# Synchronisation in the last stage's post-norm loop on the scalar engine

A Trainium2 kernel in raw Bass, reviewed for correctness before it was run.

## The reference

~~~python
import jax, jax.numpy as jnp
from jax import lax
import numpy as np
D_MODEL = 1024
BATCH = 1
SEQ = 2048
DEPTH = 2
DEC_BATCH = 1
DEC_SEQ = 64
PAST_LEN = 1024
CHUNK = 64
N_MIXERS = 2
E_A = D_MODEL
CONV_W = 31
CONV_STATE = CONV_W - 1
E_B = 2 * D_MODEL
H_B = 8
DH_B = E_B // H_B
SGU_CHUNK = 128
EPS = 1e-6
N_A = (DEPTH + 1) // 2
N_B = DEPTH // 2
kernel_name = "chunk_causal_conformer_gmlp_hybrid_step"
def rmsnorm(x, g):
    xf = x.astype(jnp.float32)
    y = xf * lax.rsqrt(jnp.mean(xf * xf, axis=-1, keepdims=True) + EPS)
    return (y * g.astype(jnp.float32)).astype(x.dtype)
def layernorm(x, g, b):
    xf = x.astype(jnp.float32)
    mu = jnp.mean(xf, axis=-1, keepdims=True)
    xc = xf - mu
    var = jnp.mean(xc * xc, axis=-1, keepdims=True)
    return (xc * lax.rsqrt(var + EPS) * g.astype(jnp.float32) + b.astype(jnp.float32)).astype(x.dtype)
def causal_dwconv(x_pad, w, b):
    out = lax.conv_general_dilated(
        x_pad, w[:, None, :].astype(x_pad.dtype), window_strides=(1,), padding='VALID',
        dimension_numbers=('NWC', 'WIO', 'NWC'), feature_group_count=x_pad.shape[-1])
    return out + b.astype(out.dtype)
def conv_mixer(h, hist, w_in, conv_w, conv_b, ln_g, ln_b, w_out):
    p = h @ w_in
    a, g_glu, z = jnp.split(p, 3, axis=-1)
    c = a * jax.nn.sigmoid(g_glu)
    c_pad = jnp.concatenate([hist.astype(c.dtype), c], axis=1)
    y = causal_dwconv(c_pad, conv_w, conv_b)
    y = jax.nn.silu(layernorm(y, ln_g, ln_b)) * jax.nn.silu(z)
    return y @ w_out, c_pad[:, -CONV_STATE:]
def block_causal_mask(n):
    cid = jnp.arange(n) // CHUNK
    return cid[None, :] <= cid[:, None]
def sgu_mixer(h, chunk_len, w_in, ln_g, ln_b, w_s, s_bias, w_out):
    B, T, _ = h.shape
    p = h @ w_in
    uv = jax.nn.gelu(p[..., :2 * E_B], approximate=False)
    z = p[..., 2 * E_B:]
    u, v = jnp.split(uv, 2, axis=-1)
    v = layernorm(v, ln_g, ln_b)
    nc = T // chunk_len
    u5 = u.reshape(B, nc, chunk_len, H_B, DH_B)
    v5 = v.reshape(B, nc, chunk_len, H_B, DH_B)
    ws = jnp.where(block_causal_mask(chunk_len)[None], w_s[:, :chunk_len, :chunk_len], 0).astype(v.dtype)
    mixed = jnp.einsum('gij,bcjgd->bcigd', ws, v5)
    mixed = mixed + jnp.transpose(s_bias[:, :chunk_len]).astype(v.dtype)[None, None, :, :, None]
    s = (u5 * mixed).reshape(B, T, E_B) * jax.nn.silu(z)
    return s @ w_out, v
def setup_inputs(seed: int = 0) -> dict:
    key = jax.random.key(seed)
    ks = jax.random.split(key, 20)
    f32 = jnp.float32
    n = jax.random.normal
    return {
        "x_prompt": n(ks[0], (BATCH, SEQ, D_MODEL), f32),
        "x_sample": n(ks[1], (DEC_BATCH, DEC_SEQ, D_MODEL), f32),
        "state_conv": n(ks[2], (N_A, DEC_BATCH, CONV_STATE, E_A), f32) * 0.5,
        "pre_norm_g": 1.0 + 0.02 * n(ks[3], (DEPTH, D_MODEL), f32),
        "post_norm_g": 1.0 + 0.02 * n(ks[4], (DEPTH, D_MODEL), f32),
        "a_w_in": n(ks[5], (N_A, D_MODEL, 3 * E_A), f32) * D_MODEL ** -0.5,
        "a_conv_w": n(ks[6], (N_A, CONV_W, E_A), f32) * CONV_W ** -0.5,
        "a_conv_b": 0.02 * n(ks[7], (N_A, E_A), f32),
        "a_ln_g": 1.0 + 0.02 * n(ks[8], (N_A, E_A), f32),
        "a_ln_b": 0.02 * n(ks[9], (N_A, E_A), f32),
        "a_w_out": n(ks[10], (N_A, E_A, D_MODEL), f32) * E_A ** -0.5,
        "b_w_in": n(ks[11], (N_B, D_MODEL, 3 * E_B), f32) * D_MODEL ** -0.5,
        "b_ln_g": 1.0 + 0.02 * n(ks[12], (N_B, E_B), f32),
        "b_ln_b": 0.02 * n(ks[13], (N_B, E_B), f32),
        "b_w_s": n(ks[14], (N_B, H_B, SGU_CHUNK, SGU_CHUNK), f32) * SGU_CHUNK ** -0.5,
        "b_s_bias": 1.0 + 0.02 * n(ks[15], (N_B, H_B, SGU_CHUNK), f32),
        "b_w_out": n(ks[16], (N_B, E_B, D_MODEL), f32) * E_B ** -0.5,
    }
def reference(x_prompt, x_sample, state_conv, pre_norm_g, post_norm_g,
              a_w_in, a_conv_w, a_conv_b, a_ln_g, a_ln_b, a_w_out,
              b_w_in, b_ln_g, b_ln_b, b_w_s, b_s_bias, b_w_out):
    xp, xs = x_prompt, x_sample
    conv_p, conv_s, v_s = [], [], []
    dec_len = xs.shape[1]
    for i in range(DEPTH):
        j = i // N_MIXERS
        hp = rmsnorm(xp, pre_norm_g[i])
        hs = rmsnorm(xs, pre_norm_g[i])
        if i % N_MIXERS == 0:
            zero_hist = jnp.zeros((xp.shape[0], CONV_STATE, E_A), xp.dtype)
            op, cp = conv_mixer(hp, zero_hist, a_w_in[j], a_conv_w[j], a_conv_b[j],
                                a_ln_g[j], a_ln_b[j], a_w_out[j])
            os_, cs = conv_mixer(hs, state_conv[j], a_w_in[j], a_conv_w[j], a_conv_b[j],
                                 a_ln_g[j], a_ln_b[j], a_w_out[j])
            conv_p.append(cp)
            conv_s.append(cs)
        else:
            op, _ = sgu_mixer(hp, SGU_CHUNK, b_w_in[j], b_ln_g[j], b_ln_b[j],
                              b_w_s[j], b_s_bias[j], b_w_out[j])
            os_, vs = sgu_mixer(hs, dec_len, b_w_in[j], b_ln_g[j], b_ln_b[j],
                                b_w_s[j], b_s_bias[j], b_w_out[j])
            v_s.append(vs)
        xp = xp + rmsnorm(op, post_norm_g[i])
        xs = xs + rmsnorm(os_, post_norm_g[i])
    new_conv_prompt = jnp.stack(conv_p)
    new_conv_sample = jnp.stack(conv_s)
    new_sgu_v_sample = jnp.stack(v_s)
    return (xp, xs, new_conv_prompt, new_conv_sample, new_sgu_v_sample)
_drawn_inputs = setup_inputs
def setup_inputs(seed=0):
    import zlib
    import numpy as np
    out = dict(_drawn_inputs(seed))
    spreads = {}
    factors = {'post_norm_g': 2.692,
     'a_ln_g': 2.868,
     'a_ln_b': 3.126,
     'b_ln_g': 2.904,
     'b_ln_b': 2.776,
     'b_s_bias': 6.014}
    for name, (base, spread) in spreads.items():
        noise = np.random.default_rng([zlib.crc32(name.encode()), seed]).standard_normal(out[name].shape)
        drawn = base * np.exp(spread * noise) if base else spread * noise
        out[name] = __import__('jax').numpy.asarray(drawn.astype(out[name].dtype))
    for name, factor in factors.items():
        out[name] = (out[name] * factor).astype(out[name].dtype)
    return out
~~~

## The kernel before

This version failed with a data race:

~~~text
RaceCondition: Single-core race (core 0)
WRITE(t7b_171) without proper synchronization with prior op WRITE(t7b_171) which is Activation instruction #758, but this WRITE is only synchronized with Activation instructions through #757.
Prior Instruction I-3387 : ACT Activation wait:S[b_main]>=1 out=[dt.float32@t7b_171_set:[[1024, 128], [1, 1024]], dt.float32@ss7_62_set:[[2, 128], [1, 1]]] in=[dt.float32@PS_set:[[4096, 128], [1, 1024]], 0, 0.03125, 0] func=ActivationFunctionType.Square  update:S[b_sq]++1
Current Instruction I-3392 : ACT Activation wait:S[b_main]>=2 out=[dt.float32@t7b_171_set:[[1024, 128], [1, 1024]], dt.float32@ss7_62_set+1:[[2, 128], [1, 1]]] in=[dt.float32@PS_set+1024:[[4096, 128], [1, 1024]], 0, 0.03125, 0] func=ActivationFunctionType.Square  update:S[b_sq]++1
~~~

Parts that the change does not touch are left out, as marked.

~~~python
from contextlib import ExitStack
import concourse.bass as bass
from concourse import mybir
P = 128
D = 1024
EA = 1024
EB = 2048
N_PROMPT, N_SAMPLE = 2048, 64
NT = N_PROMPT + N_SAMPLE
TAPS = 31
HIST = TAPS - 1
GROUPS = 8
KD = D // P
KB = EB // P
JA = EA // P
NTILES = 17
PADDED = HIST + N_PROMPT + HIST + N_SAMPLE
EPS = 1e-6
ORG = (0, 1024)
WIDTH = (1024, 1088)
TILES = (range(0, 8), range(8, 17))
CHUNKS = (((0, 512), (512, 512)), ((0, 364), (364, 364), (728, 360)))
NCH = (2, 3)
UNITS_A = 3 * JA
CONV_W = (1024, 1024 + HIST + N_SAMPLE)
NBLK = 2 * JA
VW = 512
NQ = EB // VW
P_CONVB, P_LNG, P_LNB, P_BG, P_BB = 0, 8, 16, 24, 40
NPAR = 56
# ... lines 31 to 46 left out
def build(nc, x, wa_in, wa_out, wb_v, wb_uz, wb_out, hist, conv_w, chan_par, pre_g, post_g, b_gb, ws_t, s_bias,
# ... lines 48 to 50 left out
    ALU = mybir.AluOpType
    ACT = mybir.ActivationFunctionType
    c_d = nc.dram_tensor("c_scratch", [JA, P, PADDED], fp32).ap()
    y_d = nc.dram_tensor("y_scratch", [NTILES, P, KD, P], fp32).ap()
    zs_d = nc.dram_tensor("silu_z_scratch", [NTILES, P, KD, P], fp32).ap()
    x1_d = nc.dram_tensor("x1_scratch", [NT, D], fp32).ap()
    v_d = nc.dram_tensor("v_scratch", [NT, EB], fp32).ap()
    s_d = nc.dram_tensor("s_scratch", [NTILES, P, KB, P], fp32).ap()
    ctx = ExitStack()
    with ctx:
# ... lines 61 to 73 left out
        def sem(name):
            return ctx.enter_context(nc.semaphore(name))
# ... lines 76 to 206 left out
        PS = ctx.enter_context(nc.psum_tensor("PS", [P, 8, 512], fp32))
# ... lines 208 to 246 left out
        b_ldx = [sem(f"b_ldx{i}") for i in range(3)]
        b_sh, b_sl, b_main, b_sq, b_eps, b_r2, b_pm, b_post = (sem(f"b_{n}") for n in
            ("sh", "sl", "main", "sq", "eps", "r2", "pm", "post"))
        b_st = [sem(f"b_st{i}") for i in range(3)]
# ... lines 251 to 274 left out
        A_BANKS = 6
# ... lines 276 to 307 left out
        V_TILES = tuple(NQ * len(TILES[h]) for h in range(2))
        V_DONE = (V_TILES[0], V_TILES[0] + V_TILES[1])
# ... lines 310 to 548 left out
        def _(pool):
# ... lines 550 to 659 left out
            for t in range(NTILES):
                pool.wait_ge(b_sq, t + 1)
                rsqrt(ss7[:, t % 2:t % 2 + 1], r27[:, t % 2:t % 2 + 1], rows(t), b_eps, b_r2, t + 1)
                pool.wait_ge(b_post, t + 1)
                nc.gpsimd.dma_start(rows_of(y_out, t), x7[t % 3][0:rows(t), :]).then_inc(b_st[t % 3], 16)
            pool.wait_ge(out_conv, 32)
            pool.wait_ge(u_vst, 16 * KB)
            for s in range(3):
                pool.wait_ge(b_st[s], 16 * len(range(s, NTILES, 3)))
        @block.scalar
        def _(act):
            def square_mean(out, src, acc_out, done):
                nc.scalar.activation(out, src, ACT.Square, scale=D ** -0.5, accum_out=acc_out).then_inc(done, 1)
            def n1_square(t):
                act.wait_ge(n1_ld[x_slot(t)], 16 * x_use(t))
                if t >= 2:
                    act.wait_ge(n1_tr, t - 1)
                n, s = rows(t), t % 2
                square_mean(xn[s][0:n, :], xt[x_slot(t)][0:n, :], ss1[0:n, s:s + 1], n1_sq)
            def n1_high(t):
                act.wait_ge(n1_tr, t + 1)
                b = 4 if t < 8 and t % 2 else 6
                src = banks(b).rearrange("p (k n) -> p k n", k=KD)[:, :, 0:rows(t)]
                nc.scalar.activation(in_half(HAh[half_of(t)], t), src, ACT.Copy).then_inc(n1_hi, 1)
            def a_high(n):
                act.wait_ge(a_raw[n % 3], 16 * (n // 3 + 1))
                nc.scalar.activation(kp(Wh[n % 3]), kp(raw[n % 3]), ACT.Copy).then_inc(a_hi, 1)
            def a_chunk(n, c):
                h, j, m = unit_a(n)
                c0, w = CHUNKS[h][c]
                p = a_pos[n, c]
                if m == 0:
                    act.wait_ge(a_mm, p + 1)
                    if c == 0 and n >= 3:
                        act.wait_ge(a_cst, c_stored(JA * h + j - 1))
                    nc.scalar.activation(cs[:, c0:c0 + w], PS[:, p % A_BANKS, 0:w], ACT.Sigmoid).then_inc(a_sig, 1)
                if m == 2:
                    act.wait_ge(a_mm, p + 1)
                    if c == 0 and n >= 3:
                        act.wait_ge(a_zst, c_stored(JA * h + j - 1))
                    nc.scalar.activation(zc[:, c0:c0 + w], PS[:, p % A_BANKS, 0:w], ACT.Silu).then_inc(a_zs, 1)
                if c == (1 if n < 3 else 0):
                    if 3 <= n + 2 < 2 * UNITS_A:
                        a_high(n + 2)
                    if 26 <= n < 26 + KD:
                        wo_high(0, n - 26)
                if 0 <= p - 2 < 9:
                    n1_high(6 + p)
                    if 7 + p < NTILES:
                        n1_square(7 + p)
            def wo_high(h, k):
                act.wait_ge(*wo_arrived(h, k))
                nc.scalar.activation(Woh[:, k, :], rawo[:, k, :], ACT.Copy).then_inc(wo_hi, 1)
            def o_silu(t):
                y = ob[half_of(t)].yb[y_slot(t)]
                act.wait_ge(o_nrm, t + 1)
                for k in range(KD):
                    b = y[:, k, 0:rows(t)]
                    last = nc.scalar.activation(b, b, ACT.Silu, scale=par[:, P_LNG + k:P_LNG + k + 1],
                                                bias=par[:, P_LNB + k:P_LNB + k + 1])
                last.then_inc(o_sil, 1)
            def o_square(t):
                h, n, s = half_of(t), rows(t), t % 2
                act.wait_ge(o_main, t + 1)
                if t >= TILES[h][0] + 2:
                    act.wait_ge(n2_tr, t - 1)
                if t == 0:
                    act.wait_ge(a_cst, c_stored(NBLK - 1))
                    act.wait_ge(a_zst, c_stored(NBLK - 1))
                if t == 8:
                    act.wait_ge(u_sst, 16 * KB)
                square_mean(ob[h].xn[s][0:n, :], banks(2 * s)[0:n, :], ss3[0:n, s:s + 1], o_sq)
            def n2_square(t):
                h, n, s = half_of(t), rows(t), t % 2
                act.wait_ge(o_post, t + 1)
                square_mean(ob[h].xn[s][0:n, :], ob[h].x1[s][0:n, :], ss2[0:n, s:s + 1], n2_sq)
            def o_high(t):
                o, n, s = ob[half_of(t)], rows(t), t % 2
                act.wait_ge(o_sz, t + 1)
                if t >= TILES[half_of(t)][0] + 2:
                    act.wait_ge(o_main, t - 1)
                nc.scalar.activation(o.sh[s][:, :, 0:n], o.zb[s][:, :, 0:n], ACT.Copy).then_inc(o_sh, 1)
            def n2_high(t):
                act.wait_ge(n2_tr, t + 1)
                src = banks(4).rearrange("p (k n) -> p k n", k=KD)[:, :, 0:rows(t)]
                nc.scalar.activation(in_half(HBh[half_of(t)], t), src, ACT.Copy).then_inc(n2_hi, 1)
            def o_step(h, i):
                first, n = TILES[h][0], len(TILES[h])
                if 0 <= i - 1 < n:
                    o_square(first + i - 1)
                    n2_square(first + i - 1)
                if 0 <= i + 1 < n:
                    o_high(first + i + 1)
                if 0 <= i - 2 < n:
                    n2_high(first + i - 2)
                if 0 <= i + 2 < n:
                    o_silu(first + i + 2)
                if i == n - 1:
                    for k in range(3):
                        v_high(h, 0, k)
            def v_high(h, q, k):
                s = NQ * h + q
                act.wait_ge(*v_arrived(h, q, k))
                nc.scalar.activation(Vh[s % 2][:, k, :], rawv[s % 2][:, k, :], ACT.Copy).then_inc(v_hi, 1)
            def u_high(n):
                act.wait_ge(u_raw[n % 3], 16 * (n // 3 + 1))
                nc.scalar.activation(kp(Uh[n % 3]), kp(rawu[n % 3]), ACT.Copy).then_inc(u_hi, 1)
            def v_stage(h):
                first, n = TILES[h][0], len(TILES[h])
                last = first + n - 1
                o_square(last)
                for k in range(3, 5):
                    v_high(h, 0, k)
                n2_square(last)
                n2_high(last - 1)
                for k in range(5, 7):
                    v_high(h, 0, k)
                n2_high(last)
                v_high(h, 0, 7)
                for q in range(NQ):
                    for i in range(n):
                        if q + 1 < NQ and i < KD:
                            v_high(h, q + 1, i)
                        if q + 1 == NQ and i in (2, 4):
                            u_high(2 * KB * h + i // 2 - 1)
                        u, m = v_index(h, q, i), rows(first + i)
                        act.wait_ge(v_mm, u + 1)
                        if h == 1 and u == V_DONE[0]:
                            act.wait_ge(u_sst, 16 * KB)
                        if u >= 5:
                            act.wait_ge(v_bn, u - 4)
                            act.wait_ge(v_st[u % 5], 16 * (u // 5))
                        nc.scalar.activation(vb[u % 5][0:m, :], PS[0:m, v_bank(h, q, i), :], ACT.Gelu).then_inc(v_gel, 1)
            def u_stage(h):
                for j in range(KB):
                    for m in range(2):
                        n = 2 * (KB * h + j) + m
                        to = (gu[h], sz)[m]
                        for c, (c0, w) in enumerate(CHUNKS[h]):
                            p = u_first[n] + c
                            act.wait_ge(u_mm, p + 1)
                            if c == 0 and j >= 1:
                                act.wait_ge((u_mu, u_mz)[m], KB * h + j)
                            if c == 0 and j == 0 and m == 1:
                                act.wait_ge(v_bn, V_DONE[h])
                                for s, v in enumerate(v_stored(h)):
                                    act.wait_ge(v_st[s], v)
                            nc.scalar.activation(to[:, c0:c0 + w], PS[:, u_bank(h, p), 0:w], (ACT.Gelu, ACT.Silu)[m])\
                                .then_inc((u_gel, u_silu)[m], 1)
                            if c == 0 and 2 * j + m + 2 < 2 * KB:
                                u_high(n + 2)
                            if h == 0 and c == 0 and (j, m) == (KB - 1, 1):
                                o_high(8)
                            if c == 0 and 11 <= j < 15:
                                k = 2 * (j - 11) + m
                                if h == 0:
                                    wo_high(1, k)
                                else:
                                    b_high(k)
                    if h == 0 and j >= KB - 2:
                        o_silu(j - 6)
            def b_high(k):
                act.wait_ge(*wb_arrived(k))
                nc.scalar.activation(Wbh[k // 8][:, k % 8, :], rawb[k // 8][:, k % 8, :], ACT.Copy).then_inc(b_hi, 1)
            def s_high(t):
                act.wait_ge(b_lds[t % 3], 16 * (t // 3 + 1))
                if t >= 3:
                    act.wait_ge(b_main, t - 2)
                nc.scalar.activation(s7h[t % 3][:, :, 0:rows(t)], st7[t % 3][:, :, 0:rows(t)], ACT.Copy).then_inc(b_sh, 1)
            n1_square(0)
            n1_square(1)
            for t in range(8):
                n1_high(t)
                if t in (1, 3, 5):
                    a_high(t // 2)
                if t + 2 < 9:
                    n1_square(t + 2)
            for n, c in a_order:
                a_chunk(n, c)
                if c < NCH[1] - 1:
                    continue
                if n == 45:
                    o_silu(0)
                if n == 46:
                    o_high(0)
                    o_silu(1)
            for i in range(len(TILES[0])):
                o_step(0, i)
            v_stage(0)
            u_stage(0)
            for i in range(len(TILES[1])):
                o_step(1, i)
            v_stage(1)
            u_stage(1)
            s_high(0)
            for k in range(8, KB):
                if k in (10, 12):
                    s_high((k - 8) // 2)
                b_high(k)
            for t in range(NTILES):
                act.wait_ge(b_main, t + 1)
                n, s = rows(t), t % 2
                square_mean(t7b[0:n, :], banks(2 * b_pair(t))[0:n, :], ss7[0:n, s:s + 1], b_sq)
                if t + 3 < NTILES:
                    s_high(t + 3)
        @block.vector
        def _(dve):
            def split_low(out, full, hi, done):
                nc.vector.tensor_tensor(out, full, hi.bitcast(fp32), ALU.subtract).then_inc(done, 1)
            def n1_scale(t):
                n, s = rows(t), t % 2
                dve.wait_ge(n1_r, t + 1)
                nc.vector.scalar_tensor_tensor(out=xn[s][0:n, :], in0=xt[x_slot(t)][0:n, :], scalar=rn1[0:n, s:s + 1],
                                               in1=gpre[0:n, :], op0=ALU.mult, op1=ALU.mult).then_inc(n1_sc, 1)
            def n1_low(t):
                dve.wait_ge(n1_hi, t + 1)
                b = 4 if t < 8 and t % 2 else 6
                h = half_of(t)
                src = banks(b).rearrange("p (k n) -> p k n", k=KD)[:, :, 0:rows(t)]
                split_low(in_half(HAl[h], t), src, in_half(HAh[h], t), n1_lo)
            def a_low(n):
                dve.wait_ge(a_hi, n + 1)
                split_low(kp(Wl[n % 3]), kp(raw[n % 3]), kp(Wh[n % 3]), a_lo)
            def wo_low(h, k):
                dve.wait_ge(wo_hi, KD * h + k + 1)
                split_low(Wol[:, k, :], rawo[:, k, :], Woh[:, k, :], wo_lo)
            def taps(k0, k1):
                for i in range(k0, k1):
                    b, k = i // TAPS, i % TAPS
                    h, j = b // JA, b % JA
                    a, c, w = acc[b % 2][:, 0:CONV_W[h]], cp[b % 2], CONV_W[h]
                    if k == 0:
                        dve.wait_ge(a_cld[b % 2], 16 * (b // 2 + 1))
                        if b >= 2:
                            dve.wait_ge(a_yst[b % 2], y_stored(b - 2))
                        ins = nc.vector.tensor_scalar(a, c[:, 0:w], cw[:, j, 0:1], par[:, P_CONVB + j:P_CONVB + j + 1],
                                                      ALU.mult, ALU.add)
                    else:
                        dve.wait_ge(a_tap, (TAPS - 1) * b + k)
                        ins = nc.vector.scalar_tensor_tensor(out=a, in0=c[:, k:k + w], scalar=cw[:, j, k:k + 1], in1=a,
                                                             op0=ALU.mult, op1=ALU.add)
                    ins.then_inc(a_conv if k == TAPS - 1 else a_tap, 1)
            def fill(key):
                taps(*taps_at.get(key, (0, 0)))
            def a_chunk(n, c):
                h, j, m = unit_a(n)
                c0, w = CHUNKS[h][c]
                p = a_pos[n, c]
                k0, k1 = taps_at.get(("A", n), (0, 0))
                taps(k0 + (k1 - k0) * c // NCH[h], k0 + (k1 - k0) * (c + 1) // NCH[h])
                if c == (1 if n < 3 else 0):
                    if 3 <= n + 2 < 2 * UNITS_A:
                        a_low(n + 2)
                    if 26 <= n < 26 + KD:
                        wo_low(0, n - 26)
                if m == 1:
                    dve.wait_ge(a_sig, a_count(n - 1, c))
                    dve.wait_ge(a_mm, p + 1)
                    nc.vector.tensor_tensor(cs[:, c0:c0 + w], PS[:, p % A_BANKS, 0:w], cs[:, c0:c0 + w], ALU.mult)\
                        .then_inc(a_prod, 1)
                if 0 <= p - 2 < 9:
                    n1_low(6 + p)
                    if 7 + p < NTILES:
                        n1_scale(7 + p)
            def bc(ap, n):
                return ap.unsqueeze(1).to_broadcast([P, KD, n])
            def o_normal(t):
                n = rows(t)
                b = ob[half_of(t)].yb[y_slot(t)][:, :, 0:n]
                dve.wait_ge(o_bc, t + 1)
                nc.vector.tensor_tensor(b, b, bc(PS[:, 7, 0:n], n), ALU.mult).then_inc(o_nr, 1)
                dve.wait_ge(o_nr, t + 1)
                nc.vector.tensor_tensor(b, b, bc(PS[:, 7, n:2 * n], n), ALU.subtract).then_inc(o_nrm, 1)
            def o_stats(t, half):
                n = rows(t)
                dve.wait_ge(o_ytr, 2 * t + half + 1)
                nc.vector.bn_stats(bst[0:n, half, :], PS[0:n, 6, :]).then_inc(o_bn, 1)
                if half == 1:
                    dve.wait_ge(o_bn, 2 * t + 2)
                    nc.vector.bn_aggr(mv[0:n, t % 2, :], bst[0:n, :, :]).then_inc(o_agg, 1)
            def o_mean(t):
                n, s = rows(t), slice(t % 2, t % 2 + 1)
                dve.wait_ge(o_rs, t + 1)
                nc.vector.tensor_tensor(rm3[0:n, s], mv[0:n, t % 2, 0:1], rs3[0:n, s], ALU.mult).then_inc(o_rm, 1)
            def o_gain(t):
                h, n, s = half_of(t), rows(t), t % 2
                if t == TILES[h][0]:
                    dve.wait_ge(o_g, 16 * (h + 1))
                dve.wait_ge(o_sq, t + 1)
                nc.vector.tensor_tensor(ob[h].t[0:n, :], banks(2 * s)[0:n, :], ob[h].gpost[0:n, :], ALU.mult)\
                    .then_inc(o_pm, 1)
            def o_post_norm(t):
                o, n, s = ob[half_of(t)], rows(t), t % 2
                dve.wait_ge(o_r2, t + 1)
                dve.wait_ge(o_pm, t + 1)
                dve.wait_ge(o_ldx[s], 16 * (t // 2 + 1))
                nc.vector.scalar_tensor_tensor(out=o.x1[s][0:n, :], in0=o.t[0:n, :], scalar=r23[0:n, s:s + 1],
                                               in1=o.x1[s][0:n, :], op0=ALU.mult, op1=ALU.add).then_inc(o_post, 1)
            def o_gate(t):
                o, n, s = ob[half_of(t)], rows(t), t % 2
                dve.wait_ge(o_sil, t + 1)
                dve.wait_ge(o_ldz[s], 16 * (t // 2 + 1))
                b = o.zb[s][:, :, 0:n]
                nc.vector.tensor_tensor(b, o.yb[y_slot(t)][:, :, 0:n], b, ALU.mult).then_inc(o_sz, 1)
            def n2_scale(t):
                h, n, s = half_of(t), rows(t), t % 2
                o = ob[h]
                if t == TILES[h][0]:
                    dve.wait_ge(o_g2, 16 * (h + 1))
                dve.wait_ge(n2_r, t + 1)
                nc.vector.scalar_tensor_tensor(out=o.xn[s][0:n, :], in0=o.x1[s][0:n, :], scalar=rn2[0:n, s:s + 1],
                                               in1=o.gpre[0:n, :], op0=ALU.mult, op1=ALU.mult).then_inc(n2_sc, 1)
            def o_low(t):
                o, n, s = ob[half_of(t)], rows(t), t % 2
                dve.wait_ge(o_sh, t + 1)
                split_low(o.sl[s][:, :, 0:n], o.zb[s][:, :, 0:n], o.sh[s][:, :, 0:n], o_sl)
            def n2_low(t):
                h = half_of(t)
                dve.wait_ge(n2_hi, t + 1)
                src = banks(4).rearrange("p (k n) -> p k n", k=KD)[:, :, 0:rows(t)]
                split_low(in_half(HBl[h], t), src, in_half(HBh[h], t), n2_lo)
            def o_step(h, i):
                first, n = TILES[h][0], len(TILES[h])
                if 0 <= i + 2 < n:
                    o_stats(first + i + 2, 1)
                if 0 <= i - 1 < n:
                    o_gain(first + i - 1)
                    o_post_norm(first + i - 1)
                if 0 <= i + 2 < n:
                    o_mean(first + i + 2)
                if 0 <= i + 1 < n:
                    o_gate(first + i + 1)
                if 0 <= i + 2 < n:
                    o_normal(first + i + 2)
                if 0 <= i + 1 < n:
                    o_low(first + i + 1)
                if 0 <= i + 3 < n:
                    o_stats(first + i + 3, 0)
                if 0 <= i - 2 < n:
                    n2_low(first + i - 2)
                if 0 <= i - 1 < n:
                    n2_scale(first + i - 1)
                if i == n - 1:
                    for k in range(3):
                        v_low(h, 0, k)
            def v_low(h, q, k):
                s = NQ * h + q
                dve.wait_ge(v_hi, KD * s + k + 1)
                split_low(Vl[s % 2][:, k, :], rawv[s % 2][:, k, :], Vh[s % 2][:, k, :], v_lo)
            def u_low(n):
                dve.wait_ge(u_hi, n + 1)
                split_low(kp(Ul[n % 3]), kp(rawu[n % 3]), kp(Uh[n % 3]), u_lo)
            def v_stage(h):
                first, n = TILES[h][0], len(TILES[h])
                last = first + n - 1
                v_low(h, 0, 3)
                o_gain(last)
                o_post_norm(last)
                v_low(h, 0, 4)
                n2_low(last - 1)
                v_low(h, 0, 5)
                n2_scale(last)
                v_low(h, 0, 6)
                n2_low(last)
                v_low(h, 0, 7)
                for q in range(NQ):
                    for i in range(n):
                        if q + 1 < NQ and i < KD:
                            v_low(h, q + 1, i)
                        if q + 1 == NQ and i in (2, 4):
                            u_low(2 * KB * h + i // 2 - 1)
                        if h == 0 and i < 8:
                            fill(("V", q, i))
                        u, t = v_index(h, q, i), first + i
                        m = rows(t)
                        dve.wait_ge(v_gel, u + 1)
                        nc.vector.bn_stats(vbs[0:m, i, q, :], vb[u % 5][0:m, :]).then_inc(v_bn, 1)
                dve.wait_ge(v_bn, V_DONE[h])
                dve.wait_ge(v_zero, 1)
                for i, t in enumerate(TILES[h]):
                    m = rows(t)
                    nc.vector.bn_aggr(vmv[0:m, t, :], vbs[0:m, i, :, :]).then_inc(v_agg, 1)
            def v_norm(h, j):
                first = TILES[h][0]
                parts = ((P, slice(0, 8), slice(first, first + 8), 8),)
                if h == 1:
                    parts += ((N_SAMPLE, slice(8, 9), slice(16, 17), 1),)
                count = KB * h + (h + 1) * (j + 1)
                dve.wait_ge(u_ldv, 16 * count)
                if j == 0:
                    dve.wait_ge(v_rs, h + 1)
                for n, ts, of, k in parts:
                    b = vt[0:n, ts, :]
                    nc.vector.tensor_tensor(b, b, vmv[0:n, of, 0:1].to_broadcast([n, k, P]), ALU.subtract).then_inc(u_sub, 1)
                dve.wait_ge(u_sub, count)
                for n, ts, of, k in parts:
                    b = vt[0:n, ts, :]
                    nc.vector.tensor_tensor(b, b, vrs[0:n, of].unsqueeze(2).to_broadcast([n, k, P]), ALU.mult)\
                        .then_inc(u_vn, 1)
                if h == 1:
                    dve.wait_ge(u_vn, count)
                    dve.wait_ge(u_gb, 32 * (j + 1))
# ... lines 1062 to 1169 left out
            for t in range(NTILES):
                n, s = rows(t), t % 2
                dve.wait_ge(b_sq, t + 1)
                nc.vector.tensor_tensor(t7[0:n, :], banks(2 * b_pair(t))[0:n, :], gpb[0:n, :], ALU.mult).then_inc(b_pm, 1)
                dve.wait_ge(b_r2, t + 1)
# ... lines 1175 to 1437 left out
def kernel(x_prompt, x_sample, state_conv, pre_norm_g, post_norm_g, a_w_in, a_conv_w, a_conv_b, a_ln_g, a_ln_b,
# ... lines 1439 to 1472 left out
    for name, a in ins.items():
        a = np.ascontiguousarray(a)
        arrays[f"{name}_in"] = a
        args[name] = nc.dram_tensor(f"{name}_in", a.shape, mybir.dt.from_np(a.dtype), kind="ExternalInput").ap()
    for name, shape in outs.items():
        args[name] = nc.dram_tensor(f"{name}_dram", shape, mybir.dt.float32, kind="ExternalOutput").ap()
# ... lines 1479 to 1485 left out
~~~

## The change

In the last stage ScalarE squares each projected row tile out of PSUM, sends the elementwise squares to the scratch tile `t7b`, and accumulates the mean square into one column of `ss7`. All 17 trips write the same `t7b`, so each trip now waits until the previous square has completed, counted on `b_sq`. This orders the consecutive writes that the race detector reported and leaves the rest of the pipeline alone.

~~~diff
--- before.py
+++ after.py
@@ -857,8 +857,10 @@
                     s_high((k - 8) // 2)
                 b_high(k)
             for t in range(NTILES):
                 act.wait_ge(b_main, t + 1)
+                if t >= 1:
+                    act.wait_ge(b_sq, t)
                 n, s = rows(t), t % 2
                 square_mean(t7b[0:n, :], banks(2 * b_pair(t))[0:n, :], ss7[0:n, s:s + 1], b_sq)
                 if t + 3 < NTILES:
                     s_high(t + 3)
~~~

## The check

The check is the build for the chip, then a run in the instruction-level simulator with its race detector on. The run must end, and the outputs must be finite and agree with the reference within bounds. The ways it can end:

A. it passes
B. a data race: two accesses to the same memory (SBUF, PSUM or DRAM) that nothing orders, a PSUM bank conflict among them
C. a semaphore race: a wait that different increments can meet, or an increment or clear that is not ordered with a wait and can change what the wait sees
D. deadlock or hang: instructions wait on each other for ever, whether the build finds the cycle, the simulator stops, or the run times out
E. NaN or inf turns up in an output or on the way
F. wrong values: finite, but they differ from the reference by more than the check allows
G. a read of memory that was never written or still holds another tile's data, or an access out of bounds
H. the build refuses the kernel: no space, an operand or instruction that the hardware rules do not allow, or a check of the builder such as low-precision accumulation
I. the chip stops the program with an error

## The review, before the run

**The reported pair, `t7b`.** Only `square_mean(t7b[0:n, :], ...)` is seen writing this tile, and no visible code reads it. The new `act.wait_ge(b_sq, t)` sits before the square of trip t. `b_sq` rises by one per completed square, so the value t means that squares 0 to t-1 have finished. That closes the write-after-write for every trip from 1 to 16, including the 64-row tile 16.

**Counts and deadlock.** Trip t needs t increments, and all of them come from earlier instructions on the same in-order queue. No cycle can form. GpSimd and VectorE wait for `b_sq` at t+1, which is unchanged. Only ScalarE raises `b_sq`, so no other increment can meet these waits.

**`s7h`.** `s_high(t+3)` waits for `b_main` at t+1, so the product of tile t has read its slot. Safe.

**`r27`.** GpSimd waits for `b_post` at t+1 in every trip before it stores. When it writes column t%2 again two trips later, VectorE has used the old value. Safe.

**`t7`.** VectorE rewrites it each trip after its own earlier read. The consuming operation is not shown, and no visible wait on `b_post` precedes the rewrite. This is a smaller doubt, an in-order write after a read on one engine.

**`ss7`, the place that deserves the least trust.** It has two columns. ScalarE writes column t%2 in trip t. GpSimd reads the same column for tile t-2 in `rsqrt(ss7[:, t % 2:t % 2 + 1], ...)`. ScalarE must therefore know that `b_r2` has reached t-1. The new wait says only that the squares finished, not that GpSimd consumed them.

The possible indirect orders are these:
- **Through `b_main` and the PSUM banks.** Both consumers use `b_pair(t)` although `s = t % 2` is at hand, so more than two pairs probably rotate. With four pairs and a release on `b_pm`, product t follows the bank read of tile t-4. Even with two pairs, `b_pm` of tile t-2 comes before VectorE's `dve.wait_ge(b_r2, t + 1)` for that tile, so it proves only the rsqrt of tile t-3.
- **Through the low split.** If VectorE mirrors `s_high(t + 3)` at the end of its trip, the low part of tile t was made in trip t-3. That again proves only the rsqrt of tile t-3, one short.
- **Through the loads.** The old error shows that `s_high(3)` did not order square 0 before square 1, so load 3 of `st7` is not behind the store of tile 0. If one queue issues the `st7` load and then the `x7` load for each tile, load t+2 follows the `x7` wait for the store of tile t-2. That would cover trips 2 to 14 by accident.
- **The tail.** `if t + 3 < NTILES` makes `s_high(16)` in trip 13 the last one, and it proves at most the store of tile 12. Trip 15 needs the rsqrt of tile 13 and trip 16 that of tile 14, and no visible wait gives either.

The earlier stages do have this order. `o_square` waits for `n2_tr` at t-1, which lies behind the rsqrt of tile t-2. `n1_square` does the same with `n1_tr`. The last loop has no counterpart. A product wait on `b_post` over two pairs, or a low split only two tiles ahead, would save it, but both are hidden.

**Coverage so far.** The earlier run stopped at square 1, so the later trips of this stage had not been checked: bank reuse, `x7` reuse and `ss7` reuse.

**PSUM.** VectorE reads a pair only after `b_sq`, so the two readers of one pair do not overlap. The PSUM page of the Trainium skill says that even two reads by different engines collide in one bank and quadrant, and this wait avoids it.

**Numerics and build.** No operand, shape or value changes. `D ** -0.5` inside the square gives the mean directly. A further semaphore wait raises no build question.

Chances: A 34%, B 56%, C 2%, D 2%, E 1%, F 2%, G 2%, H 1%, I 0%.

Forecast: B

## The result

The version failed with a data race.

~~~text
RaceCondition: Single-core race (core 0)
WRITE(t7_185) without proper synchronization with prior op READ(t7_185) which is DVE instruction #1349, but this WRITE is only synchronized with DVE instructions through #1348.
Prior Instruction I-6389 : DVE TensorScalarPtr wait:S[b_ldx0]>=16 out=[dt.float32@x70_182_set:[[1024, 128], [1, 1024]]] in=[dt.float32@t7_185_set:[[1024, 128], [1, 1024]], dt.float32@r27_63_set:[[2, 128], [1, 1]], dt.float32@x70_182_set:[[1024, 128], [1, 1024]]] op0=AluOpType.mult reverse0=False op1=AluOpType.add reverse1=False apply_transpose=False is_tensor_scalar_addr=False is_scalar_tensor_tensor=True is_tensor_tensor_scan=False negate_second_output=False  update:S[b_post]++1
Current Instruction I-6393 : DVE TensorTensor wait:S[b_sq]>=2 out=[dt.float32@t7_185_set:[[1024, 128], [1, 1024]]] in=[dt.float32@PS_set+1024:[[4096, 128], [1, 1024]], dt.float32@gpb_186_set:[[1024, 128], [1, 1024]]] op=AluOpType.mult  update:S[b_pm]++1
~~~

## The repair

A later version passed the same check. Against the failing version:

~~~diff
--- before.py
+++ after.py
@@ -854,18 +854,20 @@
             s_high(0)
             for k in range(8, KB):
                 if k in (10, 12):
                     s_high((k - 8) // 2)
                 b_high(k)
             for t in range(NTILES):
                 act.wait_ge(b_main, t + 1)
                 if t >= 1:
                     act.wait_ge(b_sq, t)
+                if t >= 2:
+                    act.wait_ge(b_r2, t - 1)
                 n, s = rows(t), t % 2
                 square_mean(t7b[0:n, :], banks(2 * b_pair(t))[0:n, :], ss7[0:n, s:s + 1], b_sq)
                 if t + 3 < NTILES:
                     s_high(t + 3)
         @block.vector
         def _(dve):
             def split_low(out, full, hi, done):
                 nc.vector.tensor_tensor(out, full, hi.bitcast(fp32), ALU.subtract).then_inc(done, 1)
             def n1_scale(t):
@@ -1165,18 +1167,20 @@
             u_stage(1)
             s_low(0)
             for k in range(8, KB):
                 if k in (10, 12):
                     s_low((k - 8) // 2)
                 b_low(k)
             dve.wait_ge(b_g, 16)
             for t in range(NTILES):
                 n, s = rows(t), t % 2
+                if t >= 1:
+                    dve.wait_ge(b_post, t)
                 dve.wait_ge(b_sq, t + 1)
                 nc.vector.tensor_tensor(t7[0:n, :], banks(2 * b_pair(t))[0:n, :], gpb[0:n, :], ALU.mult).then_inc(b_pm, 1)
                 dve.wait_ge(b_r2, t + 1)
                 dve.wait_ge(b_pm, t + 1)
                 dve.wait_ge(b_ldx[t % 3], 16 * (t // 3 + 1))
                 nc.vector.scalar_tensor_tensor(out=x7[t % 3][0:n, :], in0=t7[0:n, :], scalar=r27[0:n, s:s + 1],
                                                in1=x7[t % 3][0:n, :], op0=ALU.mult, op1=ALU.add).then_inc(b_post, 1)
                 if t + 3 < NTILES:
                     s_low(t + 3)
~~~

## Which parts matter

Each of these was run through the same check:

- only the part of the repair at lines 863 to 863 (from `n, s = rows(t), t % 2`) of the failing version: failed with a data race, as before
- only the part of the repair at lines 1174 to 1174 (from `dve.wait_ge(b_sq, t + 1)`) of the failing version: failed with a data race ("RaceCondition: Single-core race (core 0) / WRITE(ss7_62) without proper synchronization with prior op READ(ss7_62) which is Pool instruction #410, but this WRITE is only synchronized with Pool instructions through #407. / Prior Instruction I-1690 :  PL TensorTensor wait:S[b_eps]>=14 out=[dt.float32@r27_63_set+1:[[2, 128], [1, 1]]] in=[dt.float32@ss7_62_set+1:[[2, 128], [1, 1]], dt.float32@half_neg_53_set:[[17, 128], [1, 1]]] op=AluOpType.pow  update:S[b_r2]++1")

## Why

**The pair in the message.** The reader is the final step of the trip's post-norm (`s_low(t + 3)` still follows it in the trip), `nc.vector.scalar_tensor_tensor(out=x7[t % 3][0:n, :], in0=t7[0:n, :], ...)`. It waits for `b_ldx0` at 16. Since the code waits with `dve.wait_ge(b_ldx[t % 3], 16 * (t // 3 + 1))`, slot 0 with count 16 means trip 0. The writer is `nc.vector.tensor_tensor(t7[0:n, :], ...)`, waiting for `b_sq` at 2, which by `dve.wait_ge(b_sq, t + 1)` is trip 1.

There is one `t7` for all 17 trips, so the product of trip 1 overwrites what the final step of trip 0 reads.

**What order existed.** Within trip 0, `dve.wait_ge(b_pm, t + 1)` orders the product before the final step. This fits "only synchronized with DVE instructions through #1348", the instruction before the reader #1349. Completion of the reader is announced on `b_post`. VectorE had no wait on it in the loop, and trip 1's product waits only for the square. That square waits for `b_main` at 2 and `b_sq` at 1, and neither proves `b_post` at 1. Program order on one queue does not count for the detector between these two VectorE instructions.

The changed line did its own job and did not cause this race: the `t7` lines are the same in the version before, whose run stopped at the earlier message. The `t7b` message is gone, and the passing version keeps `act.wait_ge(b_sq, t)`.

**The same work in the earlier stage.** `o_gain` also rewrites one tile, `ob[h].t`, each trip. There ScalarE runs `n2_square(t-1)`, which waits for `o_post` at t, before `o_square(t)`. So `dve.wait_ge(o_sq, t + 1)` carries the missing order. The last loop has no second square, and the order is lost.

**The repair.** `dve.wait_ge(b_post, t)` for t >= 1 removes the reported race. At trip 1 it needs `b_post` at 1, which is the final step of trip 0. It cannot deadlock, because all t increments come from earlier VectorE instructions. It adds a true order and does not hide the pair.

`act.wait_ge(b_r2, t - 1)` for t >= 2 has nothing to do with `t7`. With that line alone the check failed as before. It removes a second race, which the run with only the `b_post` wait exposed on `ss7`. There the Pool `pow` waits for `b_eps` at 14 and reads column 1. The call passes count t + 1, so this is tile 13. ScalarE's next write of column 1 is trip 15, the last odd trip.

For trip 15 the new wait demands `b_r2` at 14, the rsqrt of tiles 0 to 13. The run without it knew Pool only through #407, three short of #410. The wait closes no cycle either: Pool's trip t-2 needs `b_sq` at t-1, which ScalarE has already given, its earlier trips need `b_post` only up to t-2, and the version with both lines ran to its end.

The two part runs and the passing version show that both lines are needed.

**Not settled.** The lines shown do not say which edges ordered `ss7` in trips 2 to 14. Load reuse, as the review supposed, would fit the report arriving only at trip 15, after the last `s_high`, but no run isolates it. The body of `rsqrt` and the number of bank pairs are not shown, so Pool #407 cannot be named.

## On a chip

For `t7` no harm on a chip is shown: the Trainium skill's VectorE page measures stale data only for a read after a write with no semaphore between, and describes the next operation as starting after the pipe has emptied, except that one which is not held starts earlier; it measures no overwrite of bytes still to be read. The `ss7` race crosses engines, which the skill's architecture overview calls a real hazard: if ScalarE's trip 15 wrote column 1 before GpSimd had read it for tile 13, that tile would be scaled by the wrong sum. No chip run is shown for either.

## The review in hindsight

The letter was right, and the `ss7` finding was real. The review wrote "Trip 15 needs the rsqrt of tile 13", and the run with only the `b_post` wait stopped on a read that counts out to tile 13. But this was the second race, not the first.

The step that went wrong is on `t7`: "This is a smaller doubt, an in-order write after a read on one engine." It let queue order on one engine lower the doubt, although the detector does not accept that order. The error of the version before already said otherwise: it was two ScalarE writes on one queue, refused for lack of a semaphore. The code also waits for its own engine elsewhere, as in `dve.wait_ge(o_nr, t + 1)` inside `o_normal`.

The review compared the last loop with the earlier stages only for the accumulator columns. The same comparison for the product tile would have shown that `n2_square` waits for `o_post` before the next `o_square`, and that the last loop has no such step. The missing wait on `b_post` had been noticed and needed more weight, although the end of the VectorE loop was not shown and could have held one.

## What to carry to other kernels

When a detector reports a same-engine pair on one scratch tile, check every other single-buffered tile in that loop for the same gap, a write after a read included, because this detector does not accept queue order alone between two compute instructions on ScalarE or on VectorE. When a loop is a shortened copy of an earlier stage, list which waits the dropped step supplied indirectly. For a buffer with two slots, prove that the consumer of trip t-2 is done, and check the last trips separately, where prefetches stop and any order they gave ends.
